# A change to a kernel

A Trainium2 kernel in Tile. Each change is traced through the code before it is run; then its result is given, and at the end why.

## The inputs

From the reference program:

~~~python
D_MODEL = 1024
BATCH = 1
SEQ = 256
DEPTH = 2
MEM_LEN = 256
MLA_HEADS = 8
MLA_NOPE = 64
MLA_ROPE = 32
MLA_V = 64
Q_LORA = 384
KV_LORA = 256
ROPE_THETA = 10000.0
Q_BLOCK = 128
HG_HEADS = 4
HG_KDIM = 128
HG_VDIM = 128
HG_CHUNK = 64
MEM_HEADS = 4
MEM_HDIM = 128
D_FF = 2816
N_BRANCH = 3
NORM_EPS = 1e-6
MLA_QK = MLA_NOPE + MLA_ROPE
HG_K = HG_HEADS * HG_KDIM
HG_V = HG_HEADS * HG_VDIM
MEM_W = MEM_HEADS * MEM_HDIM
IN_SPLITS = (Q_LORA, KV_LORA, MLA_ROPE, HG_K, HG_K, HG_V, HG_V, MEM_W, N_BRANCH * D_MODEL)
D_IN = sum(IN_SPLITS)
CHUNK = 64
MIX_WIDTH = D_MODEL
RWKV_HEADS = 8
RWKV_HEAD_DIM = 64
RWKV_WIDTH = RWKV_HEADS * RWKV_HEAD_DIM
DECAY_LORA = 64
ICL_LORA = 64
GATE_LORA = 128
RWKV_IN = 3 * RWKV_WIDTH + DECAY_LORA + ICL_LORA + GATE_LORA
RET_HEADS = 4
RET_QK_DIM = 64
RET_V_DIM = 128
RET_QK_WIDTH = RET_HEADS * RET_QK_DIM
RET_V_WIDTH = RET_HEADS * RET_V_DIM
RET_IN = 2 * RET_QK_WIDTH + 2 * RET_V_WIDTH
PROJ_WIDTH = RWKV_IN + RET_IN
LN_X_EPS = 64e-5
def setup_inputs(seed=0):
    out = dict(first_inputs(seed))
    for name, value in second_inputs(seed + 1).items():
        if name != "x":
            out[name + "_2"] = value
    return out
def setup_inputs(seed=0):
    import zlib
    import numpy as np
    out = dict(_drawn_inputs(seed))
    spreads = {}
    factors = {'q_lat_norm': 8.0,
     'kv_lat_norm': 6.675,
     'hg_out_norm': 3.937,
     'mem_norm': 8.0,
     'ffn2_norm': 2.922,
     'k_k_2': 3.215,
     'ln_x_b_2': 8.0}
    for name, (base, spread) in spreads.items():
        noise = np.random.default_rng([zlib.crc32(name.encode()), seed]).standard_normal(out[name].shape)
        drawn = base * np.exp(spread * noise) if base else spread * noise
        out[name] = __import__('jax').numpy.asarray(drawn.astype(out[name].dtype))
    for name, factor in factors.items():
        out[name] = (out[name] * factor).astype(out[name].dtype)
    return out
~~~

## The kernel

This version passes the check below. Parts that the changes do not touch are left out, as marked.

~~~python
import math
from contextlib import ExitStack
import numpy as np
import concourse.bass as bass
import concourse.tile as tile
from concourse import mybir
F32 = mybir.dt.float32
F32R = mybir.dt.float32r
I32 = mybir.dt.int32
U8 = mybir.dt.uint8
AF = mybir.ActivationFunctionType
ALU = mybir.AluOpType
AX = mybir.AxisListType
P = 128
GK = 2
RAWB = 4
HIB = 3
TMPB = {"h": 2, "si": 3, "sq": 1, "ca": 3, "cb": 2, "pt": 2}
def granules(K, cols):
    kt=K//P; out=[]
    for c0,cn in cols:
        for k0 in range(0,kt,GK):
            out.append((c0,cn,k0,min(GK,kt-k0)))
    return out
def pack(w, cols):
    K=w.shape[0]; parts=[]
    for c0,cn,k0,kn in granules(K,cols):
        b=w[k0*P:(k0+kn)*P, c0:c0+cn].reshape(kn,P,cn).transpose(1,0,2)
        parts.append(np.ascontiguousarray(b).reshape(-1))
    return np.concatenate(parts)
LV=[64,32,16,8,4,2,1]
def host_consts1():
    j=np.arange(128)[:,None]; t=np.arange(128)[None,:]
    mats=[(j>t)]
    for H in LV:
# ... lines 36 to 39 left out
    M=np.concatenate([m.astype(np.float32) for m in mats],1)
# ... lines 41 to 45 left out
    causal=np.where(j>=t,0.0,-1e30).astype(np.float32)
    invf=np.float32(10000.0)**(-np.arange(0,32,2,dtype=np.float32)/np.float32(32))
    invf=np.tile(invf.astype(np.float32)[None],(128,1))
    return np.ascontiguousarray(np.concatenate([np.eye(128,dtype=np.float32),M,masks,causal,invf],1))
W_IN_COLS=[(0,384),(384,288),(672,512),(1184,512),(1696,512),(2208,512),(2720,512)]+[(3232+i*512,512) for i in range(6)]
def host_consts2():
    j=np.arange(128)[:,None]; t=np.arange(128)[None,:]; m=63
    f=lambda x:x.astype(np.float32)
    triI=f(j<=t)-f(j<=m)*np.ones((1,128),np.float32); triE=f(j<t)-f(j<=m)*np.ones((1,128),np.float32)
    ch=np.tile(f(j>m),(1,2)); cl=np.tile(f(j<=m),(1,2))
    jj=j%64; tt=np.arange(64)[None,:]
    ic=f(jj==tt)
    lv=[f((jj//(2*mm)==tt//(2*mm))&((jj//mm)%2==0)&((tt//mm)%2==1)) for mm in (1,2,4,8,16,32)]+[f(jj<tt)]
    D=[]
    i256=np.arange(256)[None,:];
    for h in range(4):
        gam=1.0-2.0**(-5-h); d=i256-j
        same=(i256//64)==(j//64); later=(j//64)<(i256//64)
        D.append(np.where(same,gam**np.abs(d),np.where(later,gam**d.clip(0),0.0))*0.125)
    D=np.concatenate(D,1).astype(np.float32)
    f32=np.float32
    inv=(f32(1)/(f32(10000.0)**(np.arange(32,dtype=f32)*(f32(1)/f32(31))))).astype(f32)
    ang=(np.arange(256,dtype=f32)[:,None]*inv[None]).astype(f32).astype(np.float64)
    cs=np.stack([np.cos(ang),np.sin(ang)],1).astype(f32).reshape(2,128,2,32).transpose(1,0,2,3).reshape(128,128)
    fl=np.concatenate([triI,triE,ch,cl]+lv+[ic,D,cs],1).astype(f32)
    st=-(j<t).astype(np.int32); sb=-(jj<tt).astype(np.int32); inc=-(j<=t).astype(np.int32)
    return np.ascontiguousarray(fl), np.ascontiguousarray(np.concatenate([st,inc,sb],1))
W2_COLS=[(1536,256),(512,512),(0,512),(1024,512),(1792,512),(2304,512),(2816,512)]
CDEC=math.exp(-0.5)
W_IN_ORDER=[0,1,2,3,4,5,6, 7,8, 11,12, 9,10]
def pack_win(w):
    cols=[W_IN_COLS[i] for i in W_IN_ORDER]
    return pack(w,cols)
def colpack(v): return np.ascontiguousarray(v.reshape(-1,128).T)
def pack_wout2(w):
    return np.concatenate([pack(w[512:],[(0,512)]),pack(w[512:],[(512,512)]),pack(w[:512],[(0,512)]),pack(w[:512],[(512,512)])])
def rows2(inp,L):
    rr=np.concatenate([inp["k_k_2"][L],inp["k_a_2"][L],inp["r_k_2"][L].reshape(-1),inp["shift_mu_2"][L][:1536],inp["ln_x_w_2"][L],inp["ln_x_b_2"][L]])
    return np.ascontiguousarray(np.tile(rr[None],(128,1)))
def mul_cols(mu):
    o=np.zeros((128,3),np.float32); o[:64,0]=mu[1536:1600]; o[:64,1]=mu[1600:1664]; o[:,2]=mu[1664:1792]; return o
NAMES1 = ["ffn1_norm", "mix_norm", "q_lat_norm", "kv_lat_norm", "hg_out_norm", "mem_norm", "ffn2_norm"]
COLS = {}
_n = 0
for _l in range(2):
    for _k, _w in zip(NAMES1, (8, 8, 3, 2, 1, 8, 8)):
        COLS[_k, _l] = (_n, _w); _n += _w
    for _k in ("ffn1_norm_2", "mix_norm_2", "ffn2_norm_2"):
        COLS[_k, _l] = (_n, 8); _n += 8
    COLS["mul_2", _l] = (_n, 3); _n += 3
COLS["fin", 0] = (_n, 8); _n += 8
NCOL = _n
H512 = [(0, 512), (512, 512)]
UP = [(i * 512, 512) for i in range(11)]
class Krn:
    def __init__(s, tc, ctx):
        s.tc = tc; nc = s.nc = tc.nc
        e = ctx.enter_context
        s.const = e(tc.tile_pool(name="const", bufs=1))
        s.xp = e(tc.tile_pool(name="xp", bufs=1))
        s.rawp = e(tc.tile_pool(name="raw", bufs=RAWB))
        s.hip = e(tc.tile_pool(name="hi", bufs=HIB))
        s.lop = e(tc.tile_pool(name="lo", bufs=HIB))
        s.slp = e(tc.tile_pool(name="slots", bufs=1))
        s.tmp = e(tc.tile_pool(name="tmp", bufs=3))
        s.sm = e(tc.tile_pool(name="sm", bufs=3))
        s.mm = e(tc.tile_pool(name="mm", bufs=3, space=bass.MemoryType.PSUM))
        s.axp = e(tc.tile_pool(name="ax", bufs=3, space=bass.MemoryType.PSUM))
        s.bxp = e(tc.tile_pool(name="bx", bufs=2, space=bass.MemoryType.PSUM))
        s.mhalf = s.const.tile([P, 16], F32, name="mhalf")
        nc.vector.memset(s.mhalf, -0.5)
        s.x = s.const.tile([P, 2, 1024], F32, name="x")
        s.rmem = [None, None]
    def load(s, src, off, n):
        nc=s.nc
        raw=s.first if s.first is not None else s.raw(src[off:off+P*n].rearrange("(p f) -> p f",p=P))
        s.first=None
        hi=s.hip.tile([P,GK*512],F32R,tag="hi",name="hi"); lo=s.lop.tile([P,GK*512],F32R,tag="lo",name="lo")
        nc.scalar.activation(out=hi[:,:n],in_=raw,func=AF.Copy)
        nc.vector.tensor_tensor(out=lo[:,:n],in0=raw,in1=hi.bitcast(F32)[:,:n],op=ALU.subtract)
        return hi,lo
    def raw(s, src, eng=None):
        t=s.rawp.tile([P,GK*512],F32,tag="raw",name="raw"); n=src.shape[1]
        (eng or s.nc.sync).dma_start(out=t[:,:n],in_=src); return t[:,:n]
    def gemm(s, src, off, K, cols, lhs, evict):
        nc=s.nc; kt=K//P
        for ci,(c0,cn) in enumerate(cols):
            ps=[s.mm.tile([P,512],F32,tag="mm",name="mm") for t in range(2)]
            for k0 in range(0,kt,GK):
                kn=min(GK,kt-k0); n=kn*cn
                hi,lo=s.load(src,off,n); off+=P*n
                for t in range(2):
                    for k in range(kn):
                        xh,xl=lhs(k0+k,t)
                        h=hi[:,k*cn:(k+1)*cn]; l=lo[:,k*cn:(k+1)*cn]
                        st=(k0+k==0); en=(k0+k==kt-1)
                        nc.tensor.matmul(ps[t][:,:cn],lhsT=xh,rhs=h,start=st,stop=False)
                        nc.tensor.matmul(ps[t][:,:cn],lhsT=xh,rhs=l,start=False,stop=False)
                        nc.tensor.matmul(ps[t][:,:cn],lhsT=xl,rhs=h,start=False,stop=en)
            for t in range(2): evict(ci,t,ps[t])
        return off
    def new_xT(s):
        s.xh=s.xp.tile([P,8,256],F32R,tag="xh",name="xh"); s.xl=s.xp.tile([P,8,256],F32R,tag="xl",name="xl")
        s.new_r()
    def new_r(s):
        s.ss=s.sm.tile([P,2,2],F32,tag="ss",name="ss")
        s.r=[s.sm.tile([P,1],F32,tag=f"r{t}",name=f"r{t}") for t in range(2)]
    def xpart(s, n, t, gain, square=True, move=True):
        nc=s.nc
        if n==0 and t==0 and move: s.new_xT()
        xs=s.x[:,t,n*512:(n+1)*512]
        if square: s.square(n,t)
        if gain is not None and move: s.xtrans(n,t,gain)
        if square: s.rms(n,t)
    def square(s, n, t):
        nc=s.nc; xs=s.x[:,t,n*512:(n+1)*512]
        sq=s.t("sq")
        nc.scalar.activation(out=sq,in_=xs,func=AF.Square,scale=1.0/32,accum_out=s.ss[:,t,n:n+1])
    def xtrans(s, n, t, gain):
        nc=s.nc; xs=s.x[:,t,n*512:(n+1)*512]
        ps=s.bx([P,4,P])
        for k in range(4): nc.tensor.transpose(ps[:,k,:],xs[:,k*P:(k+1)*P],s.ident)
        for k in range(4):
            kk=4*n+k; g=gain[:,kk:kk+1]; oh=s.xh[:,kk,t*P:(t+1)*P]; ol=s.xl[:,kk,t*P:(t+1)*P]
            nc.scalar.activation(out=oh,in_=ps[:,k,:],func=AF.Copy,scale=g)
            nc.vector.scalar_tensor_tensor(out=ol,in0=ps[:,k,:],scalar=g,in1=oh.bitcast(F32),op0=ALU.mult,op1=ALU.subtract)
    def rms(s,n,t):
        nc=s.nc
        if n==1:
            v=s.sm.tile([P,1],F32,tag="var",name="var")
            nc.vector.tensor_scalar(v,s.ss[:,t,0:1],s.ss[:,t,1:2],1e-6,ALU.add,ALU.add)
            nc.gpsimd.tensor_tensor(out=s.r[t],in0=v,in1=s.mhalf[:,:1],op=ALU.pow)
    def resid(s, scale, gain):
        def ev(ci,t,ps):
            xs=s.x[:,t,ci*512:(ci+1)*512]
            s.nc.vector.scalar_tensor_tensor(out=xs,in0=ps,scalar=scale,in1=xs,op0=ALU.mult,op1=ALU.add)
            s.xpart(ci,t,gain)
        return ev
    def ffn(s, win, wout, gain_next, hook=None):
        nc=s.nc
        xh,xl,r=s.xh,s.xl,s.r
        hTh=[];hTl=[];sil={}
        def lhs(k,t): return xh[:,k,t*P:(t+1)*P],xl[:,k,t*P:(t+1)*P]
        def fin(t,b,si,w):
            h=s.t("h")
            nc.vector.scalar_tensor_tensor(out=h[:,:w],in0=b,scalar=r[t],in1=si,op0=ALU.mult,op1=ALU.mult)
            kn=w//P
            if t==0:
                i=len(hTh); hTh.append(s.sl(2*i,[P,4,256],F32R,"hh")); hTl.append(s.sl(2*i+1,[P,4,256],F32R,"hl"))
            ps=s.bx([P,4,P])
            for k in range(kn): nc.tensor.transpose(ps[:,k,:],h[:,k*P:(k+1)*P],s.ident)
            oh=hTh[-1][:,:kn,t*P:(t+1)*P]; ol=hTl[-1][:,:kn,t*P:(t+1)*P]
            nc.scalar.activation(out=oh,in_=ps[:,:kn,:],func=AF.Copy)
            nc.vector.tensor_tensor(out=ol,in0=ps[:,:kn,:],in1=oh.bitcast(F32),op=ALU.subtract)
        def ev(ci,t,ps):
            if ci==10:
                si=s.t("si")
                nc.scalar.activation(out=si[:,:256],in_=ps[:,:256],func=AF.Silu,scale=r[t])
                fin(t,ps[:,256:512],si[:,:256],256)
            elif ci%2==0:
                sil[t]=s.t("si")
                nc.scalar.activation(out=sil[t],in_=ps,func=AF.Silu,scale=r[t])
            else: fin(t,ps,sil[t],512)
            if hook is not None and t==1: hook(ci)
        s.gemm(win[0],win[1],1024,UP,lhs,ev)
        def lhs2(k,t): return hTh[k//4][:,k%4,t*P:(t+1)*P],hTl[k//4][:,k%4,t*P:(t+1)*P]
        s.gemm(wout[0],wout[1],2816,H512,lhs2,s.resid(0.5,gain_next))
    def sl(s,i,shape,dt=F32,name="slot"):
        return s.slp.tile(shape,dt,tag=f"s{i}",name=name)
    def ax(s,shape):
        return s.axp.tile(shape,F32,tag="ax",name="ax")
    def bx(s,shape):
        return s.bxp.tile(shape,F32,tag="bx",name="bx")
    def t(s,tag):
        return s.tmp.tile([P,512],F32,tag=tag,name=tag,bufs=TMPB[tag])
    def small(s,n,tag="sm"):
        return s.sm.tile([P,n],F32,tag=tag,name=tag)
    def rsq(s,out,ss,n,scale,eps):
        nc=s.nc
        nc.vector.tensor_scalar(out,ss,scale,eps,ALU.mult,ALU.add)
        nc.gpsimd.tensor_tensor(out=out,in0=out,in1=s.mhalf[:,:n],op=ALU.pow)
    def split(s,ps,oh,ol,gain=None):
        nc=s.nc
        if gain is None:
            nc.scalar.activation(out=oh,in_=ps,func=AF.Copy)
            nc.vector.tensor_tensor(out=ol,in0=ps,in1=oh.bitcast(F32),op=ALU.subtract)
        else:
            nc.scalar.activation(out=oh,in_=ps,func=AF.Copy,scale=gain)
            nc.vector.scalar_tensor_tensor(out=ol,in0=ps,scalar=gain,in1=oh.bitcast(F32),op0=ALU.mult,op1=ALU.subtract)
    def trans(s,ps,src):
        s.nc.tensor.transpose(ps,src,s.ident)
    def setup1b(s,consts,pos,hlb):
        nc=s.nc; c=s.const1; d=s.nc.scalar
        raw=s.raw
        st=raw(consts[:,128:1152]); s.M=c.tile([P,9*128],F32R,name="M"); nc.vector.tensor_copy(s.M[:,:1024],st)
        yield
        st=raw(consts[:,1152:2176]); nc.vector.tensor_copy(s.M[:,1024:],st[:,:128])
        s.hmask=c.tile([P,7,128],U8,name="hmask"); nc.vector.tensor_copy(s.hmask,st[:,128:].rearrange("p (a b) -> p a b",a=7))
        yield
        st=raw(consts[:,2176:2320])
        s.causal=c.tile([P,128],F32,name="causal"); nc.gpsimd.tensor_copy(s.causal,st[:,:128])
        invf=st[:,128:144]
        pi=c.tile([P,2],I32,name="posi"); d.dma_start(out=pi,in_=pos)
        pf=c.tile([P,2],F32,name="posf"); nc.vector.tensor_copy(pf,pi)
        ang=c.tile([P,2,2,16],F32,name="ang"); q=c.tile([P,2,2,16],F32,name="angq")
# ... lines 251 to 254 left out
        for k,sh in ((0,0.0),(1,0.25)):
            nc.vector.tensor_scalar(q[:,:,k],ang[:,:,k],1/(2*math.pi),sh,ALU.mult,ALU.add)
        nc.vector.tensor_scalar(q,q,12582912.0,None,ALU.add)
        nc.vector.tensor_scalar(q,q,12582912.0,None,ALU.subtract)
        for C_ in (C1,C2,C3,C4):
            nc.vector.scalar_tensor_tensor(out=ang,in0=q,scalar=-float(C_),in1=ang,op0=ALU.mult,op1=ALU.add)
        nc.vector.tensor_scalar_add(ang[:,:,1],ang[:,:,1],math.pi/2)
        nc.vector.tensor_scalar(ang,ang,-3.1415925,3.1415925,ALU.max,ALU.min)
        s.sc=c.tile([P,2,2,16],F32,name="sc")
# ... lines 264 to 271 left out
        s.lb=c.tile([P,512],F32,name="lb"); s.omlb=c.tile([P,512],F32,name="omlb")
# ... lines 273 to 276 left out
    def mixer1(s,l,W,G,memd,gain_next):
        nc=s.nc; xh,xl,r=s.xh,s.xl,s.r
        v=nc.vector; a=nc.scalar; g=nc.gpsimd; te=nc.tensor
        def lhs(k,t): return xh[:,k,t*P:(t+1)*P],xl[:,k,t*P:(t+1)*P]
        win,off=W["w_in"]
        def chunk(ci,ev):
            nonlocal off
            off=s.gemm(win,off,1024,[W_IN_COLS[ci]],lhs,lambda _,t,ps:ev(t,ps))
        nr=[s.sm.tile([P,1],F32,tag=f"nr{t}",name="nr") for t in range(2)]
        rh=[s.sm.tile([P,1],F32,tag=f"rh{t}",name="rh") for t in range(2)]
# ... lines 287 to 289 left out
        rq=[s.sm.tile([P,1],F32,tag=f"rq{t}",name="rq") for t in range(2)]
        def ev(t,ps):
            cq=s.t("h"); a.activation(out=cq[:,:384],in_=ps[:,:384],func=AF.Copy,scale=r[t])
            sq=s.t("sq"); ss=s.small(1); a.activation(out=sq[:,:384],in_=cq[:,:384],func=AF.Square,accum_out=ss)
            s.rsq(rq[t],ss,1,1/384,1e-6)
            pt=s.bx([P,4,P])
            for k in range(3): s.trans(pt[:,k],cq[:,k*P:(k+1)*P])
            for k in range(3): s.split(pt[:,k],cqh[:,k,t*P:(t+1)*P],cql[:,k,t*P:(t+1)*P],G["q_lat"][:,k:k+1])
        chunk(0,ev)
        ckv=s.sl(2,[P,2,2,256],F32R,"ckv")
        qsb=s.slp.tile([P,2,9,96],F32,tag="e0",name="qsb")
        g.memset(qsb[:,:,8,0:64],0.0)
        def ev(t,ps):
            ck=s.t("h"); a.activation(out=ck[:,:288],in_=ps[:,:288],func=AF.Copy,scale=r[t])
            sq=s.t("sq"); ss=s.small(1); a.activation(out=sq[:,:256],in_=ck[:,:256],func=AF.Square,accum_out=ss)
            rk=s.small(1,"rk"); s.rsq(rk,ss,1,1/256,1e-6)
            g.tensor_copy(qsb[:,t,8,64:96],ck[:,256:288])
            v.tensor_scalar_mul(ck[:,:256],ck[:,:256],rk)
            pt=s.bx([P,4,P])
            for k in range(2): s.trans(pt[:,k],ck[:,k*P:(k+1)*P])
            for k in range(2): s.split(pt[:,k],ckv[:,0,k,t*P:(t+1)*P],ckv[:,1,k,t*P:(t+1)*P],G["kv_lat"][:,k:k+1])
        chunk(1,ev)
        hqT=s.sl(4,[P,2,4,P],F32,"hqT"); hkT=s.sl(5,[P,2,4,P],F32,"hkT")
        def ev(t,ps):
            q=s.t("h"); a.activation(out=q,in_=ps,func=AF.Silu,scale=r[t])
            pt=s.bx([P,4,P])
            for h in range(4): s.trans(pt[:,h],q[:,h*P:(h+1)*P])
            v.tensor_copy(hqT[:,t],pt)
# ... lines 318 to 335 left out
        qT=s.slp.tile([96,8,256],F32,tag="e1",name="qT"); kT=s.slp.tile([96,8,256],F32,tag="e2",name="kT")
        def ev(ci,t,ps):
            a.activation(out=qsb[:,t,4*ci:4*ci+4,:],in_=ps[:,:384].rearrange("p (h d) -> p h d",h=4),func=AF.Copy,scale=rq[t])
            if ci==1:
                rp=qsb[:,t,:,64:96].rearrange("p h (u d) -> p h u d",u=2)
# ... lines 341 to 347 left out
                for hg in range(2):
                    pt=s.ax([P,4,P])
                    for h in range(4): s.trans(pt[:96,h],qsb[:,t,hg*4+h,:])
                    a.activation(out=qT[:,hg*4:hg*4+4,t*P:(t+1)*P],in_=pt[:96],func=AF.Copy)
                pt=s.ax([P,4,P])
                s.trans(pt[:96,0],qsb[:,t,8,:])
# ... lines 354 to 357 left out
        for p2 in range(2):
            pk=s.ax([P,2,256])
            for pp in range(2):
                p=2*p2+pp
                for k in range(2):
                    h_=hi[:,k*512+p*P:k*512+p*P+P]; l_=lo[:,k*512+p*P:k*512+p*P+P]
                    te.matmul(pk[:,pp],lhsT=h_,rhs=ckv[:,0,k],start=(k==0),stop=False)
                    te.matmul(pk[:,pp],lhsT=h_,rhs=ckv[:,1,k],start=False,stop=False)
                    te.matmul(pk[:,pp],lhsT=l_,rhs=ckv[:,0,k],start=False,stop=(k==1))
            for o in range(2):
                a.activation(out=kT[0:64,4*p2+o:4*p2+o+3:2,:],in_=pk[64*o:64*o+64],func=AF.Copy)
        vs=s.sl(8,[P,2,512],F32,"vs")
        wv,ov=W["w_uv"]
        s.gemm(wv,ov,256,[(0,512)],lambda k,t:(ckv[:,0,k,t*P:(t+1)*P],ckv[:,1,k,t*P:(t+1)*P]),lambda c,t,ps:a.activation(out=vs[:,t],in_=ps,func=AF.Copy))
        oh=s.sl(0,[P,4,256],F32R,"oh"); ol=s.sl(1,[P,4,256],F32R,"ol")
        sc=96.0**-0.5
        for t in range(2):
            po=s.ax([P,8,64])
            lsum=s.sm.tile([P,8],F32,tag="lsum",name="lsum")
            nh=4 if t==0 else 2; w=P*(t+1)
            for h0 in range(0,8,nh):
                pscore=s.ax([P,nh,w])
                for h in range(nh): te.matmul(pscore[:,h],lhsT=qT[:,h0+h,t*P:(t+1)*P],rhs=kT[:,h0+h,:w],start=True,stop=True)
                sm=s.t("ca"); smv=sm.rearrange("p (h k) -> p h k",h=nh)
                if t==1: a.activation(out=smv[:,:,:P],in_=pscore[:,:,:P],func=AF.Copy)
                v.tensor_tensor(out=smv[:,:,w-P:],in0=pscore[:,:,w-P:],in1=s.causal.rearrange("p (o k) -> p o k",o=1).to_broadcast([P,nh,P]),op=ALU.add)
                mx=s.small(4,"mx"); v.tensor_reduce(out=mx[:,:nh],in_=smv,axis=AX.X,op=ALU.max)
# ... lines 385 to 388 left out
                PT=s.t("pt"); v.tensor_copy(PT,pt.rearrange("p a b -> p (a b)"))
# ... lines 390 to 392 left out
            rl=s.sm.tile([P,8],F32,tag="rl",name="rl"); v.reciprocal(rl,lsum)
# ... lines 394 to 398 left out
        hv=s.sl(9,[P,2,512],F32,"hv"); hs=s.sl(10,[P,2,512],F32,"hs")
        chunk(4,lambda t,ps:a.activation(out=hv[:,t],in_=ps,func=AF.Copy,scale=r[t]))
        chunk(5,lambda t,ps:a.activation(out=hs[:,t],in_=ps,func=AF.Silu,scale=r[t]))
        AT=s.slp.tile([P,3,4,P],F32,tag="e2",name="AT")
# ... lines 403 to 406 left out
        for t in range(2):
# ... lines 408 to 410 left out
            for grp in range(2):
                c0=4*grp+t
                E=s.slp.tile([P,4,4,P],F32,tag=f"e{grp}",name="E")
                for h in range(4):
                    pe=s.ax([P,4,P]); pf=pe.rearrange("p a b -> p (a b)")
                    te.matmul(pf,lhsT=gh[:,t,h*P:(h+1)*P],rhs=s.M[:,c0*P:(c0+4)*P],start=True,stop=False)
                    te.matmul(pf,lhsT=gl[:,t,h*P:(h+1)*P],rhs=s.M[:,c0*P:(c0+4)*P],start=False,stop=True)
                    a.activation(out=E[:,:,h,:],in_=pe,func=AF.Exp)
                for i in range(4):
# ... lines 420 to 424 left out
                    H=LV[c-1]
# ... lines 426 to 433 left out
        for h in range(4): te.matmul(pg[:,h],lhsT=X128[:,0,h],rhs=X128[:,1,h],start=True,stop=True)
        a.activation(out=AT[:,2],in_=pg,func=AF.Copy)
        for t in range(2):
            po=s.ax([P,4,P])
            for h in range(4):
                te.matmul(po[:,h],lhsT=AT[:,t,h],rhs=hv[:,t,h*P:(h+1)*P],start=True,stop=(t==0))
                if t: te.matmul(po[:,h],lhsT=AT[:,2,h],rhs=hv[:,0,h*P:(h+1)*P],start=False,stop=True)
            sq=s.t("ca"); ss=s.small(4,"hss"); rr=s.small(4,"hrr")
            a.activation(out=sq,in_=po.rearrange("p a b -> p (a b)"),func=AF.Square)
# ... lines 443 to 450 left out
        for t in range(2):
            mt=s.raw(memd[t*P:(t+1)*P])
            if l==0:
# ... lines 454 to 457 left out
                s.rmem[t]=s.const1.tile([P,1],F32,name=f"rmem{t}"); s.rsq(s.rmem[t],ss[:,0:1],1,1/1024,1e-6)
# ... lines 459 to 463 left out
        def ev(c,t,ps):
            if c==1: a.activation(out=vm[:,t],in_=ps,func=AF.Copy,scale=s.rmem[t]); return
            k=s.t("h"); a.activation(out=k,in_=ps,func=AF.Copy,scale=s.rmem[t])
            pt=s.bx([P,4,P])
            for h in range(4): s.trans(pt[:,h],k[:,h*P:(h+1)*P])
            v.tensor_copy(kTm[:,:,t*P:(t+1)*P],pt)
        wm,om=W["w_mem_kv"]
        s.gemm(wm,om,1024,[(0,512),(512,512)],lambda k,t:(mh[0][k//4][:,k%4,t*P:(t+1)*P],mh[1][k//4][:,k%4,t*P:(t+1)*P]),ev)
        def ev(t,ps):
            q=s.t("h"); a.activation(out=q,in_=ps,func=AF.Copy,scale=r[t])
            pt=s.bx([P,4,P])
            for h in range(4): s.trans(pt[:,h],q[:,h*P:(h+1)*P])
            v.tensor_copy(mqT[:,:,t*P:(t+1)*P],pt)
# ... lines 477 to 479 left out
        for t in range(2):
            po=s.ax([P,4,P]); lsum=s.sm.tile([P,8],F32,tag="lsum",name="lsum")
            for h0 in range(0,4,2):
# ... lines 483 to 490 left out
                PT=s.t("pt"); v.tensor_copy(PT,pt.rearrange("p a b -> p (a b)"))
# ... lines 492 to 494 left out
            rl=s.sm.tile([P,8],F32,tag="rl",name="rl"); v.reciprocal(rl[:,:4],lsum[:,:4])
# ... lines 496 to 501 left out
        mT=[s.slp.tile([P,8,256],F32R,tag=f"e{i}",name="mT") for i in range(2)]
# ... lines 503 to 509 left out
            def ev(n,t,ps):
                if bi==0:
                    v.scalar_tensor_tensor(out=m[n][:,t],in0=gt[n][:,t],scalar=1.0,in1=ps,op0=ALU.add,op1=ALU.mult); return
                v.scalar_tensor_tensor(out=gt[n][:,t],in0=gt[n][:,t],scalar=1.0,in1=ps,op0=ALU.add,op1=ALU.mult)
                v.tensor_tensor(out=m[n][:,t],in0=m[n][:,t],in1=gt[n][:,t],op=ALU.add)
                if bi==2:
                    pt=s.bx([P,4,P])
                    for k in range(4): s.trans(pt[:,k],m[n][:,t,k*P:(k+1)*P])
                    s.split(pt,mT[0][:,4*n:4*n+4,t*P:(t+1)*P],mT[1][:,4*n:4*n+4,t*P:(t+1)*P])
# ... lines 519 to 521 left out
    def setup2(s,fl,msk):
        nc=s.nc; c=s.const2; d=nc.scalar
        st=s.slp.tile([P,260],F32,tag="e0",name="st"); d.dma_start(out=st,in_=fl[:,0:260])
        s.tri=c.tile([P,260],F32R,name="tri"); nc.vector.tensor_copy(s.tri,st)
        lv=s.slp.tile([P,7,64],F32,tag="e1",name="lv"); d.dma_start(out=lv,in_=fl[:,260:708].rearrange("p (a b) -> p a b",a=7))
        s.lvm=c.tile([P,7,64],U8,name="lvm"); nc.vector.tensor_copy(s.lvm,lv)
        s.ic=c.tile([P,1,64],F32,name="ic"); d.dma_start(out=s.ic[:,0],in_=fl[:,708:772])
        s.D=c.tile([P,4,256],F32,name="D"); d.dma_start(out=s.D,in_=fl[:,772:1796].rearrange("p (a b) -> p a b",a=4))
        s.rcs=c.tile([P,2,2,32],F32,name="rcs"); d.dma_start(out=s.rcs,in_=fl[:,1796:1924].rearrange("p (a b c) -> p a b c",a=2,b=2))
        s.amask=c.tile([P,1,2,P],I32,name="amask"); d.dma_start(out=s.amask,in_=msk[:,0:256].rearrange("p (o a b) -> p o a b",o=1,a=2))
        s.bmask=c.tile([P,1,64],I32,name="bmask"); d.dma_start(out=s.bmask[:,0],in_=msk[:,256:320])
    def mixer2(s,W,G,gain_next):
        nc=s.nc; xh,xl,r=s.xh,s.xl,s.r
        v=nc.vector; a=nc.scalar; g=nc.gpsimd; te=nc.tensor; d=nc.scalar
        def lhs(k,t): return xh[:,k,t*P:(t+1)*P],xl[:,k,t*P:(t+1)*P]
        win,off=W["w_in"]
        def chunk(ci,ev):
            nonlocal off
            off=s.gemm(win,off,1024,[W2_COLS[ci]],lhs,lambda _,t,ps:ev(t,ps))
        lw=s.slp.tile([P,3,512],F32,tag="e0",name="lora")
        d.dma_start(out=lw[0:65,0],in_=W["wl"]); d.dma_start(out=lw[0:65,1],in_=W["al"]); d.dma_start(out=lw[:,2],in_=W["gl"])
        rows=s.slp.tile([P,3,512],F32,tag="e1",name="rows"); d.dma_start(out=rows,in_=W["rows"][:,0:1536].rearrange("p (a b) -> p a b",a=3))
        mu=s.slp.tile([P,3,512],F32,tag="e2",name="mu"); d.dma_start(out=mu,in_=W["rows"][:,1536:3072].rearrange("p (a b) -> p a b",a=3))
        ln=s.const2.tile([P,2,512],F32,tag="ln",name="ln"); d.dma_start(out=ln,in_=W["rows"][:,3072:4096].rearrange("p (a b) -> p a b",a=2))
        lT=s.sl(16,[P,3,257],F32,"lT"); lS=s.sl(17,[P,3,256],F32,"lS")
        g.memset(lT[:,:,0:1],0.0); g.memset(lS[64:96,0:2,:],1.0)
        def ev(t,ps):
            p=s.t("h"); a.activation(out=p[:,:256],in_=ps[:,:256],func=AF.Copy,scale=r[t])
            pt=s.bx([P,4,P])
            s.trans(pt[:64,0],p[:,0:64]); s.trans(pt[:64,1],p[:,64:128]); s.trans(pt[:,2],p[:,128:256])
            c=slice(1+t*P,1+(t+1)*P)
            a.activation(out=lT[0:64,0:2,c],in_=pt[0:64,0:2],func=AF.Copy); a.activation(out=lT[:,2,c],in_=pt[:,2],func=AF.Copy)
            o=slice(t*P,(t+1)*P)
            for i,n in ((0,64),(1,64),(2,P)):
# ... lines 556 to 562 left out
        def shifted(ci,tile_,mi,ps_):
            def ev(t,ps):
                prev=ps_
                a.activation(out=tile_[:,t],in_=ps,func=AF.Copy,scale=r[t])
                if t==0: g.memset(prev[0:1,0],0.0)
                else: g.dma_start(out=prev[0:1,1],in_=tile_[127:128,0])
                g.dma_start(out=prev[1:P,t],in_=tile_[0:P-1,t])
                if t==1:
                    for u in range(2):
                        (g if mi!=1 else v).tensor_tensor(out=prev[:,u],in0=prev[:,u],in1=tile_[:,u],op=ALU.subtract)
                        v.tensor_tensor(out=prev[:,u],in0=prev[:,u],in1=mu[:,mi],op=ALU.mult)
                        v.tensor_tensor(out=tile_[:,u],in0=tile_[:,u],in1=prev[:,u],op=ALU.add)
# ... lines 575 to 595 left out
        bon=s.sm.tile([P,2,8],F32,tag="bon",name="bon")
        h8=lambda x:x.rearrange("p (h d) -> p h d",h=8)
        bc8=lambda x:x.rearrange("p (h o) -> p h o",o=1).to_broadcast([P,8,64])
        for t in range(2):
# ... lines 600 to 602 left out
            ss=s.small(8,"kss"); v.tensor_reduce(out=ss,in_=h8(sq),axis=AX.X,op=ALU.add)
            v.tensor_scalar_max(ss,ss,1e-24); g.tensor_tensor(out=ss,in0=ss,in1=s.mhalf[:,:8],op=ALU.pow)
            v.tensor_tensor(out=h8(kkt),in0=h8(kkt),in1=bc8(ss),op=ALU.mult)
            v.scalar_tensor_tensor(out=kht,in0=at[:,t],scalar=-1.0,in1=rows[:,1],op0=ALU.add,op1=ALU.mult)
            v.scalar_tensor_tensor(out=kht,in0=kht,scalar=1.0,in1=kt,op0=ALU.add,op1=ALU.mult)
            pI=s.ax([P,512]); pE=s.ax([P,512])
            for (pp,c) in ((pI,0),(pE,128)):
                te.matmul(pp,lhsT=s.tri[:,c:c+P],rhs=sgh[:,t],start=True,stop=False)
                te.matmul(pp,lhsT=s.tri[:,c:c+P],rhs=sgl[:,t],start=False,stop=True)
            Em=s.t("si"); a.activation(out=Em,in_=pI,func=AF.Exp,scale=CDEC)
            Ep=s.t("si"); a.activation(out=Ep,in_=pI,func=AF.Exp,scale=-CDEC)
# ... lines 614 to 621 left out
            for src,dst in ((bt,bkT[t][:,0]),(kt_,bkT[t][:,1]),(Ex,arT[t][:,:,0]),(Ep,arT[t][:,:,1])):
                pt=s.ax([P,4,P])
                for p in range(4): s.trans(pt[:,p],src[:,p*P:(p+1)*P])
                a.activation(out=dst,in_=pt,func=AF.Copy)
            rk=s.t("h"); g.tensor_tensor(out=rk,in0=rtile[:,t],in1=kht,op=ALU.mult)
            g.tensor_tensor(out=rk,in0=rk,in1=rows[:,2],op=ALU.mult)
            v.tensor_reduce(out=bon[:,t],in_=h8(rk),axis=AX.X,op=ALU.add)
        shifted(3,vt,2,s.sl(3,[P,2,512],F32,"prev"))
        mixT=[s.slp.tile([P,8,256],F32R,tag=f"e{i}",name="mixT") for i in range(2)]
        Gs=[[s.sl(i,[P,4,2,P],F32,"G") for i in ids] for ids in ((16,17,3,4),(0,1,9,10))]
        XG=[s.sl(6+t,[P,2,8,64],F32,"XG") for t in range(2)]
        def unit(t,h,c): return Gs[t][2*(c//2)+h%2][:,h//2,c%2]
# ... lines 634 to 637 left out
        def grams(t):
            C=XG[t][:,0]; Go=XG[t][:,1]
            for c in range(2):
                for p0 in (0,2):
                    for o in range(2):
# ... lines 643 to 647 left out
                        else:
                            for b in blk: v.tensor_tensor(out=q3(C[b,h0:h0+3:2]),in0=q3(pg[b,:,0,b]),in1=s.bmask[b].to_broadcast([64,2,64]),op=ALU.bitwise_and)
                            a.activation(out=Go[b0,h0:h0+3:2],in_=pg[b0,:,0,b1],func=AF.Copy)
                            v.tensor_tensor(out=q3(Gs[t][o][:,p0:p0+2,1]),in0=q3(pg[:,:,1]),in1=s.amask[:,:,1].to_broadcast([P,2,P]),op=ALU.bitwise_and)
        def inv_steps(t):
            C=XG[t][:,0]; Go=XG[t][:,1]
            B=s.sl(14+t,[P,8,P],F32,"B")
            g.memset(B[b0,:,b1],0.0); g.memset(B[b1,:,b0],0.0)
            src=C
            for lv in range(7):
                M=s.t("pt").rearrange("p (a b) -> p a b",a=8)
# ... lines 659 to 664 left out
                for u in range(2):
                    for b in blk: a.activation(out=B[b,u::2,b],in_=pt[blk[u],:,b],func=AF.Copy)
                yield
                if lv==6: break
# ... lines 669 to 676 left out
            W=s.t("ca").rearrange("p (a b) -> p a b",a=8)
# ... lines 678 to 682 left out
        def interleave(gens):
            gens=list(gens)
            while gens:
                gens=[x for x in gens if next(x,1) is None]
        S0=s.sl(5,[P,4,P],F32,"S0"); g.memset(S0,0.0)
        def outputs(t):
            pr=s.ax([P,8,64])
            for h in range(8):
                if t and h%2==0: te.matmul(pr[:,h:h+2],lhsT=arT[t][:,h//2,0],rhs=S0[:,h//2],start=True,stop=False)
                te.matmul(pr[:,h],lhsT=unit(t,h,2),rhs=vt[:,t,h*64:(h+1)*64],start=(t==0),stop=(t==0 or h%2==1))
            R=s.t("ca"); v.tensor_copy(R,pr.rearrange("p a b -> p (a b)"))
            pu=s.ax([P,8,64])
            for h in range(8): te.matmul(pu[:,h],lhsT=unit(t,h,0),rhs=R[:,h*64:(h+1)*64],start=True,stop=True)
            U=s.t("ca"); v.tensor_copy(U,pu.rearrange("p a b -> p (a b)"))
            if t==0:
                pS=s.ax([P,4,P])
                for p in range(4):
                    te.matmul(pS[:,p],lhsT=bk0[:,0,p*P:(p+1)*P],rhs=U[:,p*P:(p+1)*P],start=True,stop=False)
                    te.matmul(pS[:,p],lhsT=bk0[:,1,p*P:(p+1)*P],rhs=vt[:,0,p*P:(p+1)*P],start=False,stop=True)
                for o in (0,64):
                    v.tensor_tensor(out=S0[o:o+64,:,o:o+64],in0=pS[o:o+64,:,o:o+64],in1=fac[o:o+64].rearrange("p (a b) -> p a b",b=2)[:,:,0:1].to_broadcast([64,4,64]),op=ALU.mult)
            py=s.ax([P,8,64])
            for h in range(8):
                if t and h%2==0: te.matmul(py[:,h:h+2],lhsT=arT[t][:,h//2,1],rhs=S0[:,h//2],start=True,stop=False)
                te.matmul(py[:,h],lhsT=unit(t,h,3),rhs=vt[:,t,h*64:(h+1)*64],start=(t==0),stop=False)
                te.matmul(py[:,h],lhsT=unit(t,h,1),rhs=U[:,h*64:(h+1)*64],start=False,stop=(t==0 or h%2==1))
            mean=s.small(8,"mean"); v.tensor_reduce(out=mean,in_=py,axis=AX.X,op=ALU.add)
            v.tensor_scalar_mul(mean,mean,1/64)
# ... lines 711 to 723 left out
        rqk=s.sl(18,[P,4,256],F32,"rqk"); rvg=s.slp.tile([P,2,2,512],F32,tag="e2",name="rvg")
        def ev_qk(t,ps):
            x=s.t("h"); a.activation(out=x,in_=ps,func=AF.Copy,scale=r[t])
            m=s.t("si"); n=s.t("si")
            x4,m4,n4=[z.rearrange("p (h u d) -> p h u d",h=8,u=2) for z in (x,m,n)]
            bc=lambda i:s.rcs[:,t,i].rearrange("p (a d) -> p a d",a=1).to_broadcast([P,16,32])
            x3,m3,n3=[z.rearrange("p (h d) -> p h d",h=16) for z in (x,m,n)]
            v.tensor_tensor(out=m3,in0=x3,in1=bc(0),op=ALU.mult); g.tensor_tensor(out=n3,in0=x3,in1=bc(1),op=ALU.mult)
            v.tensor_tensor(out=x4[:,:,0],in0=m4[:,:,0],in1=n4[:,:,1],op=ALU.subtract)
            v.tensor_tensor(out=x4[:,:,1],in0=n4[:,:,0],in1=m4[:,:,1],op=ALU.add)
            pt=s.bx([P,4,P])
            for k in range(4): s.trans(pt[:,k],x[:,k*P:(k+1)*P])
            a.activation(out=rqk[:,:,t*P:(t+1)*P],in_=pt,func=AF.Copy)
        def ret_chunks(which):
            if 4 in which: chunk(4,ev_qk)
            if 5 in which: chunk(5,lambda t,ps:a.activation(out=rvg[:,0,t],in_=ps,func=AF.Copy,scale=r[t]))
            if 6 in which: chunk(6,lambda t,ps:a.activation(out=rvg[:,1,t],in_=ps,func=AF.Silu,scale=r[t]))
        def ret_core():
            RA=s.xp.tile([P,4,384],F32,tag="xl",name="RA")
            for h in range(4):
                pb=64*(h%2); pr=h//2
                pa=s.bx([P,512])
                te.matmul(pa[:,0:256],lhsT=rqk[pb:pb+64,2+pr,0:P],rhs=rqk[pb:pb+64,pr,:],start=True,stop=True)
                te.matmul(pa[:,256:384],lhsT=rqk[pb:pb+64,2+pr,P:256],rhs=rqk[pb:pb+64,pr,P:256],start=True,stop=True)
                v.tensor_tensor(out=RA[:,h,0:256],in0=pa[:,0:256],in1=s.D[:,h],op=ALU.mult)
                v.tensor_tensor(out=RA[:,h,256:384],in0=pa[:,256:384],in1=s.D[:,h,0:128],op=ALU.mult)
            for t in range(2):
                po=s.bx([P,4,P])
                for h in range(4):
                    te.matmul(po[:,h],lhsT=RA[:,h,t*P:(t+1)*P],rhs=rvg[:,0,0,h*P:(h+1)*P],start=True,stop=(t==0))
                    if t: te.matmul(po[:,h],lhsT=RA[:,h,256:384],rhs=rvg[:,0,1,h*P:(h+1)*P],start=False,stop=True)
                sq=s.t("si"); ss=s.small(4,"hss"); rr=s.small(4,"hrr")
                a.activation(out=sq,in_=po.rearrange("p a b -> p (a b)"),func=AF.Square)
                v.tensor_reduce(out=ss,in_=sq.rearrange("p (a b) -> p a b",a=4),axis=AX.X,op=ALU.add)
                s.rsq(rr,ss,4,1/128,1e-6)
                y=s.t("si")
                for h in range(4): v.scalar_tensor_tensor(out=y[:,h*P:(h+1)*P],in0=po[:,h],scalar=rr[:,h:h+1],in1=rvg[:,1,t,h*P:(h+1)*P],op0=ALU.mult,op1=ALU.mult)
                pt=s.bx([P,4,P])
                for k in range(4): s.trans(pt[:,k],y[:,k*P:(k+1)*P])
                s.split(pt,mixT[0][:,4:8,t*P:(t+1)*P],mixT[1][:,4:8,t*P:(t+1)*P])
        ret_chunks((4,5)); grams(0); grams(1)
        interleave(inv_steps(t) for t in range(2))
        outputs(0); ret_chunks((6,)); ret_core(); outputs(1)
        wt,ot=W["w_out"]
        ps=[[s.mm.tile([P,512],F32,tag="mm",name="mm") if n+t<2 else s.bx([P,512]) for t in range(2)] for n in range(2)]
        ev=s.resid(1.0,gain_next)
        for half in (1,0):
            for n in range(2):
                for k0 in range(0,4,GK):
                    hi,lo=s.load(wt,ot,GK*512); ot+=P*GK*512
                    for t in range(2):
                        for k in range(GK):
                            xk=[m_[:,4*half+k0+k,t*P:(t+1)*P] for m_ in mixT]; h_=hi[:,k*512:(k+1)*512]; l_=lo[:,k*512:(k+1)*512]
                            st=(half==1 and k0+k==0); en=(half==0 and k0+k==3)
                            te.matmul(ps[n][t],lhsT=xk[0],rhs=h_,start=st,stop=False)
                            te.matmul(ps[n][t],lhsT=xk[0],rhs=l_,start=False,stop=False)
                            te.matmul(ps[n][t],lhsT=xk[1],rhs=h_,start=False,stop=en)
                if half==0:
                    for t in range(2): ev(n,t,ps[n][t])
    def renorm(s, row):
        nc = s.nc
        g = s.raw(row).rearrange("p (a b) -> p a b", a=2)
        r1 = s.r; s.new_r()
        for t in range(2):
            for n in range(2):
                xs = s.x[:, t, n * 512:(n + 1) * 512]
                nc.vector.scalar_tensor_tensor(out=xs, in0=xs, scalar=r1[t], in1=g[:, n], op0=ALU.mult, op1=ALU.mult)
                nc.scalar.activation(out=s.t("sq"), in_=xs, func=AF.Square, scale=1.0 / 32, accum_out=s.ss[:, t, n:n + 1])
                s.rms(n, t)
            nc.vector.tensor_tensor(out=s.r[t], in0=s.r[t], in1=r1[t], op=ALU.mult)
    def final(s, row, store):
        nc = s.nc
        g = s.raw(row).rearrange("p (a b) -> p a b", a=2)
        for t in range(2):
            for n in range(2):
                xs = s.x[:, t, n * 512:(n + 1) * 512]
                if n == 0:
                    nc.gpsimd.tensor_tensor(out=xs, in0=xs, in1=g[:, n], op=ALU.mult)
                    nc.scalar.activation(out=xs, in_=xs, func=AF.Copy, scale=s.r[t])
                else: nc.vector.scalar_tensor_tensor(out=xs, in0=xs, scalar=s.r[t], in1=g[:, n], op0=ALU.mult, op1=ALU.mult)
                (nc.sync if n == 0 else nc.scalar).dma_start(out=store[t * P:(t + 1) * P, n * 512:(n + 1) * 512], in_=xs)
def blocks(tc, A, out):
    nc = tc.nc
    with ExitStack() as ctx:
        s = Krn(tc, ctx)
        s.ident = s.const.tile([P, P], F32, name="ident"); nc.scalar.dma_start(out=s.ident, in_=A["consts1"][:, 0:128])
        s.first = s.raw(A["ffn1_up"][0:P * GK * 512].rearrange("(p f) -> p f", p=P), nc.scalar)
        for n in range(2):
            for t in range(2):
                nc.sync.dma_start(out=s.x[:, t, n * 512:(n + 1) * 512], in_=A["x"][t * P:(t + 1) * P, n * 512:(n + 1) * 512])
                if n + t == 0: s.cols = s.const.tile([P, NCOL], F32, name="cols"); nc.scalar.dma_start(out=s.cols, in_=A["cols"])
        col = lambda k, l: s.cols[:, COLS[k, l][0]:COLS[k, l][0] + COLS[k, l][1]]
        lay = lambda k, l: (A[k], l * (A[k].shape[0] // 2))
        with tc.tile_pool(name="const1", bufs=1) as s.const1:
            setup = s.setup1b(A["consts1"], A["pos"], A["hlb"])
            def hook(ci):
                if ci % 2 == 0: next(setup, None)
            for n in range(2):
                for t in range(2): s.xpart(n, t, col("ffn1_norm", 0), square=False)
            for n in range(2):
                for t in range(2): s.xpart(n, t, None, move=False)
            for l in range(2):
                s.ffn(lay("ffn1_up", l), lay("ffn1_down", l), col("mix_norm", l), hook if l == 0 else None)
                W = {k: lay(k, l) for k in ("w_in", "w_uq", "w_uk", "w_uv", "w_mem_kv", "w_o", "w_out")}
                G = {"q_lat": col("q_lat_norm", l), "kv_lat": col("kv_lat_norm", l), "hg_out": col("hg_out_norm", l), "mem": col("mem_norm", l)}
                s.mixer1(l, W, G, A["mem"], col("ffn2_norm", l))
                if l == 1:
                    s.gb = s.const.tile([P, 8], F32, name="gb"); nc.vector.tensor_tensor(out=s.gb, in0=s.cols[:, COLS["fin", 0][0]:COLS["fin", 0][0] + 8], in1=col("ffn1_norm_2", 0), op=ALU.mult)
                s.ffn(lay("ffn2_up", l), lay("ffn2_down", l), col("ffn1_norm", 1) if l == 0 else s.gb)
        with tc.tile_pool(name="const2", bufs=1) as s.const2:
            s.renorm(A["final_rows"][:, 0:1024])
            s.setup2(A["consts2"], A["masks2"])
            for l in range(2):
                s.ffn(lay("ffn1_up_2", l), lay("ffn1_down_2", l), col("mix_norm_2", l))
                W = {"w_in": lay("w_in_2", l), "w_out": lay("w_out_2", l), "wl": A["wl"][l], "al": A["al"][l], "gl": A["gl"][l], "rows": A["rows"][l]}
                s.mixer2(W, {"mul": col("mul_2", l)}, col("ffn2_norm_2", l))
                s.ffn(lay("ffn2_up_2", l), lay("ffn2_down_2", l), col("ffn1_norm_2", 1) if l == 0 else None)
            s.final(A["final_rows"][:, 1024:2048], out)
def layout(inp):
    D_FF = 2816
    both = lambda f: np.concatenate([f(0), f(1)])
    def up(gate, upw):
        parts = [x for i in range(5) for x in (gate[:, i * 512:(i + 1) * 512], upw[:, i * 512:(i + 1) * 512])] + [gate[:, 2560:], upw[:, 2560:]]
        return pack(np.concatenate(parts, 1), UP)
    A = {}
    A["x"] = inp["x"][0]; A["mem"] = inp["mem"][0]
    A["pos"] = np.ascontiguousarray(inp["positions"].reshape(2, 128).T)
    A["hlb"] = np.ascontiguousarray(np.tile(inp["hg_lower_bounds"][None], (128, 1, 1)))
    A["consts1"] = host_consts1()
    A["consts2"], A["masks2"] = host_consts2()
    cols = np.zeros((P, NCOL), np.float32)
    for (k, l), (o, w) in COLS.items():
        cols[:, o:o + w] = mul_cols(inp["shift_mu_2"][l]) if k == "mul_2" else colpack(inp["final_norm"] if k == "fin" else inp[k][l])
    A["cols"] = cols
    A["final_rows"] = np.ascontiguousarray(np.tile(np.concatenate([inp["final_norm"], inp["final_norm_2"]])[None], (P, 1)))
    for f in ("ffn1", "ffn2"):
        A[f + "_up"] = both(lambda l: up(inp[f"w_{f}_in"][l][:, :D_FF], inp[f"w_{f}_in"][l][:, D_FF:]))
        A[f + "_down"] = both(lambda l: pack(inp[f"w_{f}_out"][l], H512))
        A[f + "_up_2"] = both(lambda l: up(inp[f"{f}_w_gate_2"][l], inp[f"{f}_w_up_2"][l]))
        A[f + "_down_2"] = both(lambda l: pack(inp[f"{f}_w_down_2"][l], H512))
    A["w_in"] = both(lambda l: pack_win(inp["w_in"][l]))
    A["w_uq"] = both(lambda l: pack(inp["w_uq"][l], [(0, 384), (384, 384)]))
    for k in ("w_uk", "w_uv"): A[k] = both(lambda l: pack(inp[k][l], [(0, 512)]))
    A["w_mem_kv"] = both(lambda l: pack(inp["w_mem_kv"][l], H512))
    A["w_o"] = both(lambda l: np.concatenate([pack(inp[n][l], H512) for n in ("w_o_mla", "w_o_mem", "w_o_hg")]))
    A["w_out"] = both(lambda l: pack(inp["w_out"][l], H512))
    A["w_in_2"] = both(lambda l: pack(inp["w_in_2"][l], W2_COLS))
    A["w_out_2"] = both(lambda l: pack_wout2(inp["w_out_2"][l]))
    A["wl"] = np.concatenate([inp["w_lora_up_2"], inp["w0_2"][:, None]], 1)
    A["al"] = np.concatenate([inp["a_lora_up_2"], inp["a0_2"][:, None]], 1)
    A["gl"] = inp["g_lora_up_2"]
    A["rows"] = np.stack([rows2(inp, l) for l in range(2)])
    return {k: np.ascontiguousarray(v) for k, v in A.items()}
def kernel(**inputs):
    import concourse.bacc as bacc
    from concourse.bass_utils import run_bass_kernel_spmd
    A = layout({k: np.asarray(v) for k, v in inputs.items()})
    nc = bacc.Bacc("TRN2", target_bir_lowering=False, num_devices=1)
    arrays, aps = {}, {}
    for k, a in A.items():
        name = f"in_{k}_dram"
        arrays[name] = a
        aps[k] = nc.dram_tensor(name, a.shape, mybir.dt.from_np(a.dtype), kind="ExternalInput").ap()
    out = nc.dram_tensor("out_0_dram", (1, 256, 1024), F32, kind="ExternalOutput").ap()
    with tile.TileContext(nc) as tc:
        blocks(tc, aps, out[0])
    r = run_bass_kernel_spmd(nc, [arrays], core_ids=[0])
    return r.results[0]["out_0_dram"]
~~~

## The check

Each version is built for the chip and then run in the instruction-level simulator with its race detector on. The run must end, and the outputs must be finite and agree with the reference within bounds. A version can fail by a data race, a semaphore race, a deadlock, NaN or inf, wrong values, a read of memory that it has not written, or a refusal by the build. The simulator fills memory that was never written with NaN and refuses most reads of bytes that still belong to an earlier tile. Tile gives a tile its slot at its first write; tiles of one tag take their slots in the order in which the code first writes them, while other ready work may be reordered; a deadlock over slots is found when the kernel is built.

## Change 1, to the kernel above

~~~diff
--- before.py
+++ after.py
@@ -123,6 +123,9 @@
         hi=s.hip.tile([P,GK*512],F32R,tag="hi",name="hi"); lo=s.lop.tile([P,GK*512],F32R,tag="lo",name="lo")
         nc.scalar.activation(out=hi[:,:n],in_=raw,func=AF.Copy)
         nc.vector.tensor_tensor(out=lo[:,:n],in0=raw,in1=hi.bitcast(F32)[:,:n],op=ALU.subtract)
+        if s.after:
+            f=s.after.pop(0)
+            if f is not None: f()
         return hi,lo
     def raw(s, src, eng=None):
         t=s.rawp.tile([P,GK*512],F32,tag="raw",name="raw"); n=src.shape[1]
@@ -807,11 +810,11 @@
     with ExitStack() as ctx:
         s = Krn(tc, ctx)
         s.ident = s.const.tile([P, P], F32, name="ident"); nc.scalar.dma_start(out=s.ident, in_=A["consts1"][:, 0:128])
+        s.cols = s.const.tile([P, NCOL], F32, name="cols"); nc.scalar.dma_start(out=s.cols, in_=A["cols"])
         s.first = s.raw(A["ffn1_up"][0:P * GK * 512].rearrange("(p f) -> p f", p=P), nc.scalar)
         for n in range(2):
             for t in range(2):
                 nc.sync.dma_start(out=s.x[:, t, n * 512:(n + 1) * 512], in_=A["x"][t * P:(t + 1) * P, n * 512:(n + 1) * 512])
-                if n + t == 0: s.cols = s.const.tile([P, NCOL], F32, name="cols"); nc.scalar.dma_start(out=s.cols, in_=A["cols"])
         col = lambda k, l: s.cols[:, COLS[k, l][0]:COLS[k, l][0] + COLS[k, l][1]]
         lay = lambda k, l: (A[k], l * (A[k].shape[0] // 2))
         with tc.tile_pool(name="const1", bufs=1) as s.const1:
@@ -820,8 +823,7 @@
                 if ci % 2 == 0: next(setup, None)
             for n in range(2):
                 for t in range(2): s.xpart(n, t, col("ffn1_norm", 0), square=False)
-            for n in range(2):
-                for t in range(2): s.xpart(n, t, None, move=False)
+            s.after = [None] + [lambda n=n, t=t: s.xpart(n, t, None, move=False) for n in range(2) for t in range(2)]
             for l in range(2):
                 s.ffn(lay("ffn1_up", l), lay("ffn1_down", l), col("mix_norm", l), hook if l == 0 else None)
                 W = {k: lay(k, l) for k in ("w_in", "w_uq", "w_uk", "w_uv", "w_mem_kv", "w_o", "w_out")}
~~~

### Trace

1. The hunks in order.
 - Hunk 1: `load` gains `if s.after: f=s.after.pop(0)` and calls `f` when it is not None, after the hi/lo split of a granule. It touches no tile itself.
 - Hunk 2: the allocation and DMA of `cols` move up, ahead of `s.first = s.raw(...)`, on the scalar queue. Pools `const` and `raw` are involved.
 - Hunk 3: the line removed from the x loop is the old `cols` line.
 - Hunk 4: four direct calls `s.xpart(n, t, None, move=False)` become a list of one None and four lambdas, run from `load`. They touch tags `sq`, `ss`, `var`, `r0`, `r1`.

2. Hunk 1, the name `s.after`. `__init__` as printed does not set it. Is it read before it exists? `load` is called only from `gemm` and `mixer2`; the first `gemm` is in `s.ffn(lay("ffn1_up", l), ...)`, which comes after `s.after = [None] + [...]`. The calls in between are `xpart(..., square=False)`, which reach `new_xT` and `xtrans`, not `load`. The attribute exists in time. Once emptied, the list is falsy, so later loads do nothing.

3. Hunks 2 and 3. `s.cols` is first read by `xtrans` through `gain[:,kk:kk+1]`. It is written by `nc.scalar.dma_start(out=s.cols, in_=A["cols"])`, now earlier in the code, and Tile derives the wait from that write. `s.ident` and `s.first` are unchanged. `raw` holds RAWB = 4 slots, with `s.first` still its first tile. Size and count are the same, so only the issue order differs.

4. Hunk 4, the lambdas. `n=n, t=t` binds each pair at creation, giving (0,0), (0,1), (1,0), (1,1). With `move=False`, `new_xT` is not called again, so `s.ss` and `s.r` stay the tiles made in the first xpart pass, the same objects `ffn` captures with `xh,xl,r=s.xh,s.xl,s.r`. With `gain` None, each call is `s.square(n,t)` and then `s.rms(n,t)`.

5. Which call writes `r[t]`? In `rms`, `if n==1:` guards the whole body, whose last line is `nc.gpsimd.tensor_tensor(out=s.r[t],in0=v,in1=s.mhalf[:,:1],op=ALU.pow)`. So r[0] is written by the (1,0) lambda and r[1] by the (1,1) lambda. `rms(1,t)` reads `ss[:,t,0:1]` and `ss[:,t,1:2]`; the first comes from an earlier lambda and the second from the same one. Those reads are covered.

6. When do the lambdas run? `gemm` for `UP` has K=1024, so kt=8, and with GK=2 k0 takes 0, 2, 4, 6: four loads per column chunk, then `for t in range(2): evict(ci,t,ps[t])`. For ci=0:
 - load 1 (k0=0) pops None;
 - load 2 (k0=2) pops (0,0): square into ss[:,0,0];
 - load 3 (k0=4) pops (0,1): square into ss[:,1,0];
 - load 4 (k0=6) pops (1,0): square into ss[:,0,1], then r[0] is written.
 Four entries of five are gone; (1,1) remains.

7. Are both r tiles written before the first eviction? Eviction ci=0, t=0 takes `ci%2==0` and runs `nc.scalar.activation(out=sil[t],in_=ps,func=AF.Silu,scale=r[t])` with r[0], written in load 4. Eviction ci=0, t=1 runs the same line with r[1]. Its only writer is the (1,1) lambda, popped at load 5, which is k0=0 of ci=1, later in the code. No earlier write exists: `new_r` only calls `s.sm.tile(...)`, with no memset, and the removed block was what wrote it before `ffn`.

8. Could Tile move the write ahead of the read? Dependencies follow the order in which the code issues the instructions. A read followed by a write is a write-after-read, so the `pow` into r[1] is held behind the Silu. A reorder cannot supply the value; r[1] has no slot or content when the activation asks for it. The per-partition scale operand is a real read of [P,1], so the ScalarE instruction consumes unwritten bytes.

9. The remaining places. From ci=1 on, r[1] is written at load 5, so `fin` reads it properly. The `sq` tag has one buffer and its contents are never read, so its reuse in the lambdas only serialises ScalarE writes. `var` has three slots for two uses. `hook(0)` advances `setup`, whose partly left-out body uses `raw` and const1 tiles; its printed lines do not touch r. The mixers' loads come long after the list is empty.

10. Weighing. The leading None shifts the list by one, so five entries meet four loads, and the Silu of ci=0, t=1 reads r[1] before its first write. This is certain on every schedule. The expected result is a read of never-written memory, at build or in simulation; NaN in the Silu result would only be its consequence. No other fault precedes it.

Verdict before the run: it reads memory that it has not written, or goes out of bounds (chance of passing: 3 in 100).

### Result

The version read memory that it had not written, or went out of bounds.

~~~text
RuntimeError: Attempt to read data for sbuf tensor r1_108 (id: 15) accessed memory that's uninitialized
~~~

## Trying a fix

Steps 6, 7 and 10 found this fault: the tensor `r1_108` in the message is the tile `r1`, read by the `Silu` of ci=0, t=1 while its writer, the (1,1) entry, waits for load 5. A repair must run all four entries within four loads; dropping the leading `None` does so.

~~~diff
--- before.py
+++ after.py
@@ -824,5 +824,5 @@
             for n in range(2):
                 for t in range(2): s.xpart(n, t, col("ffn1_norm", 0), square=False)
-            s.after = [None] + [lambda n=n, t=t: s.xpart(n, t, None, move=False) for n in range(2) for t in range(2)]
+            s.after = [lambda n=n, t=t: s.xpart(n, t, None, move=False) for n in range(2) for t in range(2)]
             for l in range(2):
                 s.ffn(lay("ffn1_up", l), lay("ffn1_down", l), col("mix_norm", l), hook if l == 0 else None)
~~~

Loads 1 to 4 of ci=0 now pop (0,0), (0,1), (1,0) and (1,1), so both `pow` writes stand in the code before either eviction, and each reads two `ss` columns already written. No tile is added: `var` still has two uses in three slots, and `sq` is only reused in turn. The first square merely follows the first split. A second hidden fault is unlikely, as the squares and their order are those of the passing kernel. Chance of passing: 95 in 100.

The patched version passed the check.

The pass confirms that four entries met by four loads cure the read. It gives up the one-load delay of the `None` and leaves `if f is not None` without use. "A repair must run all four entries within four loads" is too strong: by the printed code, direct calls of (0,1) and (1,1) before `ffn` would also do. A direct call of (1,1) alone would not, because its `rms` reads `ss[:,1,0:1]`, which (0,1) writes. The moved `cols` lines were not tested alone, and the patched version was not run on a chip.

## Why change 1 failed

The rule is Tile's: dependencies follow the order in which the code issues instructions, so a tile's write has to be issued before its read. Before the change, the direct `xpart` loop ahead of `ffn` gave that order. The failing version was not run on a chip, but it would be harmed there too: the scale would be whatever SBUF held.

The trace in hindsight. Steps 5 to 7 decided it, and their counts hold on recount; the result agrees with them.

Step 2 says "`load` is called only from `gemm` and `mixer2`". `mixer1` also uses granules, in `h_=hi[:,k*512+p*P:k*512+p*P+P]`, whose `hi` comes from lines left out, so "only" is not supported. The conclusion survives, because `mixer1` runs after the first `ffn`.

Step 9 rested partly on `setup1b`, which is partly left out. Its "contents are never read" holds for the `sq` of `square`, but `mixer2` reduces `h8(sq)`, whose `sq` comes from lines left out, so it is not shown for the whole tag. Step 1 counts four hunks where the diff has three: its hunks 2 and 3 are one. Step 4 calls both `s.ss` and `s.r` the objects that `ffn` captures, but `xh,xl,r=s.xh,s.xl,s.r` takes only `s.r` of the two; the lambdas look up `s.ss` when they run, and no `new_r` call comes before that. None of these slips touches the verdict. The trace named no second fault, and the pass of the patched version showed none.

To carry over. When work that ran before a loop is handed out one piece per iteration, count the pieces, placeholders included, against the iterations that occur before the first reader of each piece's result.
